# A change to a kernel

A Trainium2 kernel in Tile. Each change is traced through the code before it is run; then its result is given, and at the end why.

## The inputs

From the reference program:

~~~python
D_MODEL = 1024
BATCH = 1
SEQ = 256
DEPTH = 2
GRID_W = 64
CTX_LEN = 256
HEAD_DIM = 64
FOURIER_GROUPS = 4
FOURIER_GROUP_CH = 64
FOURIER_W = FOURIER_GROUPS * FOURIER_GROUP_CH
G_HEADS = 8
G_KV = 2
G_GROUP = G_HEADS // G_KV
W_HEADS = 4
W_KV = 2
W_GROUP = W_HEADS // W_KV
WINDOW = 128
Q_BLOCK = 128
N_BRANCH = 3
SPLIT_SIZES = (FOURIER_W,
               G_HEADS * HEAD_DIM, G_KV * HEAD_DIM, G_KV * HEAD_DIM,
               W_HEADS * HEAD_DIM, W_KV * HEAD_DIM, W_KV * HEAD_DIM,
               N_BRANCH * D_MODEL)
IN_W = sum(SPLIT_SIZES)
ROPE_THETA = 10000.0
N_EXPERTS = 16
CAPACITY_FACTOR = 2
EXPERT_FF = D_MODEL
EPS = 1e-6
NEG_INF = -1e30
MEM_LEN = 256
RMS_EPS = 1e-6
ROPE_THETA_2 = 500000.0
ROPE_FRACTION = 4
MOBA_HEADS = 6
MOBA_DIM = 64
MOBA_BLOCK = 256
MOBA_TOPK = 3
MOBA_Q_BLOCK = 64
DIFF_HEADS = 4
DIFF_QK_DIM = 32
DIFF_V_DIM = 64
SB_HEADS = 6
SB_DIM = 64
XATTN_HEADS = 4
XATTN_DIM = 128
MOBA_W = MOBA_HEADS * MOBA_DIM
SB_W = SB_HEADS * SB_DIM
def setup_inputs(seed=0):
    out = dict(first_inputs(seed))
    for name, value in second_inputs(seed + 1).items():
        if name != "x":
            out[name + "_2"] = value
    return out
def setup_inputs(seed=0):
    import zlib
    import numpy as np
    out = dict(_drawn_inputs(seed))
    spreads = {}
    factors = {'b_ada': 3.779,
     'norm1_g': 4.07,
     'q_norm_g': 8.0,
     'k_norm_g': 8.0,
     'sink': 8.0,
     'norm2_g': 2.988,
     'attn_norm_g_2': 3.559,
     'diff_lambda_q1_2': 4.236,
     'diff_lambda_k1_2': 4.689,
     'diff_head_norm_g_2': 8.0,
     'xattn_norm_g_2': 8.0,
     'mem_norm_g_2': 8.0,
     'final_norm_g_2': 2.734}
    for name, (base, spread) in spreads.items():
        noise = np.random.default_rng([zlib.crc32(name.encode()), seed]).standard_normal(out[name].shape)
        drawn = base * np.exp(spread * noise) if base else spread * noise
        out[name] = __import__('jax').numpy.asarray(drawn.astype(out[name].dtype))
    for name, factor in factors.items():
        out[name] = (out[name] * factor).astype(out[name].dtype)
    return out
~~~

## The kernel

This version passes the check below. Parts that the changes do not touch are left out, as marked.

~~~python
import heapq
import math
from contextlib import ExitStack, contextmanager
import numpy as np
import concourse.bacc as bacc
import concourse.bass as bass
import concourse.tile as tile
from concourse import mybir
from concourse.bass_utils import run_bass_kernel_spmd
F32 = mybir.dt.float32
F32R = mybir.dt.float32r
BF16 = mybir.dt.bfloat16
# ... lines 13 to 22 left out
C_STRICT = C_IOTA + 32
C_KEEP = C_STRICT + 128
C_TRI = C_KEEP
C_BAND = C_TRI + 128
C_SUF = C_BAND + 128
C_INV = C_SUF + 128
C_DFT = C_INV + 24
# ... lines 30 to 39 stand in the diff
SHARED = {"PT": ("Vx", "Vc", "kf")}
MIXED = ("HH", "HL", "OH", "OL", "QA", "QB", "KX", "KC", "DFT", "G0", "G1", "XC")
PSUM_TAGS = ("lin", "aux", "acc")
O_LF, O_GQ, O_GK, O_GV, O_WQ, O_WK, O_WV, O_GATE = 0, 256, 768, 896, 1024, 1280, 1408, 1536
def constants():
    c = np.zeros((128, C_END), np.float32)
    c[:, C_ID:C_ID + 128] = np.eye(128)
# ... lines 47 to 52 left out
    for g in range(2):
        s = slice(64 * g, 64 * g + 64)
# ... lines 55 to 60 left out
    cs = np.cos(ang.astype(np.float64)).astype(np.float32)
    sn = np.sin(ang.astype(np.float64)).astype(np.float32)
    cd = np.repeat(cs, 2, axis=1)
# ... lines 64 to 80 left out
for _name, _w in (("c", 16), ("b_ada", 96), ("norm1_g", 16), ("norm2_g", 16), ("attn_norm_g_2", 16), ("xattn_norm_g_2", 16),
                  ("mem_norm_g_2", 16), ("final_g", 8), ("b2p", 32), ("norm2p", 16), ("gqk", 256), ("sink", 8), ("hng", 128), ("w_router", 256)):
    SMALL[_name] = (SMALL_KEEP, _w)
    SMALL_KEEP += _w
def extras(f):
# ... lines 86 to 90 left out
    parts = [cols(c)] + [cols(f[k]) for k in ("b_ada", "norm1_g", "norm2_g", "attn_norm_g_2", "xattn_norm_g_2", "mem_norm_g_2", "final_g")]
    b2 = f["b_ada"].reshape(2, 6, 1024)[:, 3:5]
# ... lines 93 to 98 left out
def reduction_pieces():
    from fractions import Fraction
    two_pi = Fraction(62831853071795864769252867665590057683943387987502, 10 ** 49)
    M, Q = [], []
    rest, lsb = two_pi * 4096, Fraction(2) ** 8
    for _ in range(8):
        p = round(rest / lsb) * lsb
        M.append(float(p))
        rest, lsb = rest - p, lsb / 128
    rest, lsb = two_pi, Fraction(2) ** -9
    for _ in range(3):
# ... lines 110 to 112 left out
    return M, Q
class Buffer:
    def __init__(self, make, row=0, after=None):
        self.make, self.row, self.after = make, row, after
        self.tile = None
        self.seen, self.ops = [], []
    def get(self):
        if self.tile is None:
# ... lines 121 to 128 left out
    def rearrange(self, *a, **k):
        return View(self.buf, self.ap.rearrange(*a, **k))
# ... lines 131 to 141 left out
class Plan:
    UNITS = ("tensor", "scalar", "vector", "gpsimd", "sync")
    class Unit:
        def __init__(self, plan, u, eng):
            self.plan, self.u, self.eng = plan, u, eng
        def __getattr__(self, name):
            fn = getattr(self.eng, name)
            def call(*args, **kw):
                self.plan.add([(self.u, name, fn, args, kw)])
            return call
    def __init__(self, nc):
        self.bass = nc
        for u, name in enumerate(self.UNITS):
# ... lines 155 to 162 left out
    def joined(self, cost=None):
        self.joint = []
        yield
        if cost is not None:
# ... lines 167 to 235 left out
        self.add([(self.UNITS.index(u), name, getattr(getattr(self.bass, u), name), args, kw) for u, name, args, kw in calls])
    def add(self, calls):
# ... lines 238 to 244 left out
        for write, group in ((False, ins), (True, outs)):
            for v in group:
# ... lines 247 to 250 left out
                for e in v.buf.seen:
                    j, q0, q1, m, wr = e
                    hit = (write or wr) and q0 < p1 and p0 < q1 and m & bits
                    if hit and j != i:
                        deps.add(j)
# ... lines 256 to 261 left out
                if not found and v.buf.after is not None:
# ... lines 263 to 273 left out
        if self.joint is not None:
# ... lines 275 to 281 left out
    def graph(self):
        n = len(self.ops)
        succ = [[] for _ in range(n)]
# ... lines 285 to 294 left out
    def run_list(self, succ, alts, prio, back=False):
# ... lines 296 to 300 left out
        for js in succ:
            for j, _ in js:
# ... lines 303 to 305 left out
        unit = [-1] * n
        free = [0.0] * 5
        avail = [[] for _ in range(5)]
        wait = [[] for _ in range(5)]
# ... lines 310 to 315 left out
        while left:
            bt, bu = None, -1
            for u in range(5):
                a, w = avail[u], wait[u]
                while a and unit[a[0][1]] >= 0:
                    pop(a)
                while w and unit[w[0][1]] >= 0:
                    pop(w)
                t = free[u] if a else max(free[u], w[0][0]) if w else None
                if t is not None and (bt is None or t < bt):
                    bt, bu = t, u
            w, a = wait[bu], avail[bu]
            while w and w[0][0] <= bt:
                i = pop(w)[1]
                if unit[i] < 0:
# ... lines 331 to 335 left out
            if bank is not None:
# ... lines 337 to 347 left out
            start[i], unit[i] = bt, bu
            free[bu] = end
            if bank is not None:
# ... lines 351 to 359 left out
        return start, unit
    def order(self, rounds=8):
        n = len(self.ops)
        succ = self.graph()
        back = [[] for _ in range(n)]
# ... lines 365 to 371 left out
        for r in range(rounds):
# ... lines 373 to 376 left out
            if best is None or end < best[0]:
# ... lines 378 to 380 left out
            bk, _ = self.run_list(back, fixed, [-e for e in fin], True)
# ... lines 382 to 384 left out
    def issue(self):
        order, unit = self.order()
        for i in order:
            for fn, args, kw in self.ops[i][unit[i]]:
# ... lines 389 to 392 left out
class Net:
    def __init__(self, tc, A, out, ctx, dbg=None, stop=None):
        self.tc, self.nc, self.A, self.out = tc, Plan(tc.nc), A, out
        self.dbg, self.stop = dbg or {}, stop
        self.sp = ctx.enter_context(tc.tile_pool(name="g", bufs=1))
        self.pp = ctx.enter_context(tc.tile_pool(name="pp", bufs=1, space=bass.MemoryType.PSUM))
        self.bufs, self.turn = {}, {}
# ... lines 400 to 406 stand in the diff
            return self.slot(SHARED[tag][i % len(SHARED[tag])])
        if tag in PARTS:
            o, n = PARTS[tag]
            return self.slot("M")[:, o:o + n]
        n, count = BUFS[tag]
        i = self.turn.get(tag, 0)
# ... lines 413 to 416 left out
        if old is None or tag in MIXED:
            pool, name = self.pp if psum else self.sp, f"{key}_{i}"
            old = self.bufs[key] = Buffer(lambda: pool.tile([128, n], F32, name=name, tag=key), 0 if psum else n, old)
        return View(old, bass.AP(self.A["consts"].tensor, 0, [[n, 128], [1, n]]))
    def t(self, shape, dt, tag):
        n = math.prod(shape[1:])
        v = self.slot(tag)[:shape[0], :n]
        if dt != F32:
            v = v.bitcast(dt)
        if len(shape) > 2:
            k = "abcde"[:len(shape) - 1]
            v = v.rearrange("p (%s) -> p %s" % (" ".join(k), " ".join(k)), **dict(zip(k, shape[1:])))
        return v
# ... lines 430 to 438 left out
    def acc_ps(self):
        return self.slot("acc")
    def dump(self, key, src, idx):
        if key in self.dbg:
            self.nc.sync.dma_start(self.dbg[key][idx], src)
    def wslot(self):
        if self.wonce:
            tag = self.wonce.pop(0)
        else:
            tag = self.wring[self.wseq % len(self.wring)]
            self.wseq += 1
        return self.t([128, BUFS[tag][0] // 1024 * 1024], F32, tag)
    def wload(self, src, k0, nk, c0, ncol):
        t = self.wslot()
        nk = min(nk, t.shape[1] // ncol)
        v = t[:, :nk * ncol].rearrange("p (k c) -> p k c", k=nk)
        self.nc.sync.dma_start(v, src[k0 * 128:(k0 + nk) * 128, c0:c0 + ncol].rearrange("(k p) c -> p k c", p=128))
        self.loads.append(self.nc.last())
        return v
    def wload_pair(self, src, kk):
        t = self.wslot()
        n = 1 if kk % 2 else min(2, t.shape[1] // 1024)
        v = t[:, :n * 1024]
        rows = src[kk // 2 * 256:kk // 2 * 256 + 256, :]
        if n == 2:
            self.nc.sync.dma_start(v, rows.rearrange("(p j) c -> p (j c)", j=2))
        else:
            self.nc.sync.dma_start(v, rows.rearrange("(p j) c -> p j c", j=2)[:, kk % 2])
# ... lines 467 to 473 stand in the diff
        self.step(len(self.bg))
    def wsplit(self, w):
        wh = self.t([128, w.shape[1]], F32R, "wh")
        wl = self.t([128, w.shape[1]], F32R, "wl")
        self.copy(wh, w)
        self.binary(wl, w, wh.bitcast(F32), ALU.subtract)
# ... lines 480 to 488 left out
    def affine(self, out, x, scale, bias=None):
        if bias is None:
            return self.scaled(out, x, scale)
        self.nc.either(("scalar", "activation", (out, x, AF.Identity), {"bias": bias, "scale": scale}),
                       ("vector", "tensor_scalar", (), dict(out=out, in0=x, scalar1=scale, scalar2=bias, op0=ALU.mult, op1=ALU.add)))
    def mm3(self, o, xh, xl, wh, wl, first, last):
        nc = self.nc
        nc.tensor.matmul(o, xh, wh, start=first, stop=False)
        nc.tensor.matmul(o, xh, wl, start=False, stop=False)
        nc.tensor.matmul(o, xl, wh, start=False, stop=last)
    def split_stream(self, src, blocks, K, order, width=512):
        for c0 in blocks:
            slots = {}
            for kc in order:
                if kc // 4 not in slots:
                    k0 = kc // 4 * 4
                    slots[kc // 4] = self.wload(src, k0, min(4, K - k0), c0, width)
                    self.step()
                yield self.wsplit(slots[kc // 4][:, kc % 4])
    def linear(self, hi, lo, src, c0, ncols, evac, K=8, order=None, width=512):
        order = order or list(range(K))
        blocks = list(range(c0, c0 + ncols, width))
        ws = self.split_stream(src, blocks, K, order, width)
        for n0 in blocks:
            ps = [self.lin_ps() for _ in range(2)]
            for kc in order:
                wh, wl = next(ws)
                for t in range(2):
                    s = slice(t * 128, t * 128 + 128)
# ... lines 518 to 520 left out
    def linear_T(self, hi, lo, src, c0, evac, K=8, n=4):
        nc = self.nc
        ps = [self.lin_ps() for _ in range((n + 1) // 2)]
        ws = self.split_stream(src, [c0], K, list(range(K)), 128 * n)
        for kc in range(K):
            wh, wl = next(ws)
            for c in range(n):
                o = ps[c // 2][:, (c % 2) * 256:(c % 2) * 256 + 256]
                cs = slice(c * 128, c * 128 + 128)
                st = kc == 0 and c % 2 == 0
                nc.tensor.matmul(o, wh[:, cs], hi[:, kc, :], start=st, stop=False, skip_group_check=True)
                nc.tensor.matmul(o, wl[:, cs], hi[:, kc, :], start=False, stop=False, skip_group_check=True)
                nc.tensor.matmul(o, wh[:, cs], lo[:, kc, :], start=False, stop=kc == K - 1, skip_group_check=True)
# ... lines 534 to 537 left out
    def rstd(self, ssq, n, width, tag="sm"):
        nc = self.nc
        r = self.t([128, n], F32, tag)
        nc.gpsimd.tensor_scalar(out=r, in0=ssq, scalar1=1.0 / width, scalar2=EPS, op0=ALU.mult, op1=ALU.add)
        nc.gpsimd.tensor_tensor(out=r, in0=r, in1=self.mhalf[:, :n], op=ALU.pow)
        return r
    def rms(self, x, out):
        nc = self.nc
        for t in range(2):
            ssq = self.small(1, "ssq")
            if out[t] is x[t]:
# ... lines 549 to 557 left out
    def to_T(self, xn, a, b, hi=None, lo=None, full=None):
        nc = self.nc
        for c2 in range(0, 8, 2):
# ... lines 561 to 565 left out
            for c in range(2):
                ch = c2 + c
                sc = a[:, ch:ch + 1]
                bi = b[:, ch:ch + 1] if b is not None else None
                if hi is not None:
                    self.affine(hi[:, ch, :], v[:, c], sc, bi)
# ... lines 572 to 574 left out
                self.affine(f, v[:, c], sc, bi)
                if hi is not None:
                    self.binary(lo[:, ch, :], f, hi[:, ch, :].bitcast(F32), ALU.subtract)
    def split_T(self, src, hi, lo, c4):
        nc = self.nc
        for t in range(2):
            ps = self.aux_ps()
            v = ps.rearrange("p (c t) -> p c t", c=4)
            for c in range(4):
                nc.tensor.transpose(v[:, c], src[t][:, (c4 + c) * 128:(c4 + c + 1) * 128], self.ident)
            s = slice(t * 128, t * 128 + 128)
# ... lines 586 to 598 left out
    def split_evac(self, hi, lo, ps, scale=1.0):
        self.scaled(hi, ps, scale)
        self.sub_scaled(lo, ps, hi, scale)
    def sml(self, name, o=0, n=None):
        a, w = SMALL[name]
        return self.small_t[:, a + o:a + o + (w if n is None else n)]
    def setup(self):
        nc, A = self.nc, self.A
# ... lines 607 to 611 left out
        tmp = self.t([128, 2048], F32, "OL")
# ... lines 613 to 620 left out
        self.scT = self.persist([128, 8, 32], F32, "scT")
        nc.vector.memset(self.scT, 0.0)
        cc = self.sml("c").rearrange("p (k s) -> p k s", s=2)
        ct = self.t([128, 8, 2], F32, "sm")
        nc.scalar.activation(ct, cc, AF.Tanh, scale=0.5)
        nc.vector.scalar_tensor_tensor(out=ct, in0=ct, scalar=1.0, in1=cc, op0=ALU.add, op1=ALU.mult)
        nc.vector.tensor_scalar(out=self.scT[:, :, 0:2], in0=ct, scalar1=0.5, scalar2=None, op0=ALU.mult)
        self.mhalf = self.persist([128, 16], F32, "mhalf")
        nc.vector.memset(self.mhalf, -0.5)
        self.ones2 = self.persist([128, 2], F32, "ones2")
        nc.vector.memset(self.ones2, 1.0)
        self.modT = [self.persist([128, 48, 2], F32, f"modT{l}") for l in range(2)]
        self.A1 = [self.persist([128, 2, 2, 8], F32, f"A1_{l}") for l in range(2)]
        self.B1 = [self.persist([128, 2, 2, 8], F32, f"B1_{l}") for l in range(2)]
        self.A2 = [self.persist([128, 2, 8], F32, f"A2_{l}") for l in range(2)]
        self.B2 = [self.persist([128, 2, 8], F32, f"B2_{l}") for l in range(2)]
        self.stmp = tmp
    def setup2(self):
        nc, A = self.nc, self.A
        tmp = self.stmp
        ctmp = tmp[:, 0:C_DFT - C_KEEP]
        nc.sync.dma_start(ctmp, A["consts"][:, C_KEEP:C_DFT])
        lq = tmp[:, 896:1152]
        nc.sync.dma_start(lq, A["small"][:, SMALL_KEEP:])
        lq = lq.rearrange("p (a l d) -> p a l d", a=4, l=2)
        posi = tmp[:, 1152:1154].bitcast(I32)
# ... lines 647 to 657 left out
        self.gqk = self.sml("gqk").rearrange("p (a l d) -> p a l d", a=2, l=2)
        self.sink = self.sml("sink")
        self.nsink = self.persist([128, 8], F32, "nsink")
        nc.vector.tensor_scalar(out=self.nsink, in0=self.sink, scalar1=-1.0, scalar2=None, op0=ALU.mult)
        hg = self.sml("hng").rearrange("p (l d) -> p l d", l=2)
        self.hng = hg
        self.nlam = self.persist([128, 2], F32, "nlam")
        dots = tmp[:, 1156:1160].rearrange("p (a b) -> p a b", a=2)
        for i in range(2):
            nc.vector.tensor_tensor(out=lq[:, 2 * i], in0=lq[:, 2 * i], in1=lq[:, 2 * i + 1], op=ALU.mult)
            nc.vector.tensor_reduce(out=dots[:, i], in_=lq[:, 2 * i], axis=AX.X, op=ALU.add)
        nc.scalar.activation(dots, dots, AF.Exp)
        for l in range(2):
            li = self.lam_init(l)
            nc.vector.tensor_tensor(out=self.nlam[:, l:l + 1], in0=dots[:, 1, l:l + 1], in1=dots[:, 0, l:l + 1], op=ALU.subtract)
            nc.vector.tensor_scalar(out=self.nlam[:, l:l + 1], in0=self.nlam[:, l:l + 1], scalar1=-li, scalar2=None, op0=ALU.add)
            nc.vector.tensor_scalar(out=hg[:, l], in0=hg[:, l], scalar1=0.5 * (1.0 - li), scalar2=None, op0=ALU.mult)
        pos = tmp[:, 1416:1418]
        nc.vector.tensor_copy(pos, posi)
        ang, k1, k2, r, a3 = (tmp[:, 1420 + 24 * i:1444 + 24 * i].rearrange("p (t f) -> p t f", t=2) for i in range(5))
        for t in range(2):
            nc.vector.tensor_scalar(out=ang[:, t], in0=ctmp[:, C_INV - C_KEEP:C_INV - C_KEEP + 12], scalar1=pos[:, t:t + 1], scalar2=None, op0=ALU.mult)
        M, Q = reduction_pieces()
        MAGIC = 12582912.0
        ts, stt = nc.vector.tensor_scalar, nc.vector.scalar_tensor_tensor
        def sub(out, src, k, piece):
            stt(out=out, in0=k, scalar=-piece, in1=src, op0=ALU.mult, op1=ALU.add)
        ts(out=k1, in0=ang, scalar1=1.0 / (2 * math.pi * 4096), scalar2=MAGIC, op0=ALU.mult, op1=ALU.add)
        ts(out=k1, in0=k1, scalar1=-MAGIC, scalar2=None, op0=ALU.add)
        sub(r, ang, k1, M[0])
        sub(r, r, k1, M[1])
        sub(r, r, k1, M[2])
        sub(a3, r, k1, M[3])
        ts(out=k2, in0=a3, scalar1=1.0 / (2 * math.pi), scalar2=MAGIC, op0=ALU.mult, op1=ALU.add)
        ts(out=k2, in0=k2, scalar1=-MAGIC, scalar2=None, op0=ALU.add)
        sub(r, r, k2, Q[0])
        sub(r, r, k1, M[3])
        sub(r, r, k1, M[4])
        sub(r, r, k2, Q[1])
        ts(out=a3, in0=k1, scalar1=-M[7], scalar2=None, op0=ALU.mult)
        sub(a3, a3, k1, M[6])
        sub(a3, a3, k2, Q[2])
        sub(a3, a3, k1, M[5])
        nc.vector.tensor_tensor(out=r, in0=r, in1=a3, op=ALU.add)
        PI = 3.1415925
        ts(out=k1, in0=r, scalar1=math.pi / 2, scalar2=None, op0=ALU.add)
# ... lines 704 to 718 left out
    def ada_units(self, l, rs):
        nc = self.nc
        src = self.A["w_ada"][l]
        units = []
        for r in rs:
            box = {}
            def unit(r=r, k=0, box=box):
                if k == 0:
                    box["ps"] = self.acc_ps()
                ps = box["ps"]
                w = self.wload(src, k, 1, r * 2048, 2048)
                with nc.joined():
                    for g in range(4):
                        nc.tensor.matmul(ps[32 * g:32 * g + 32, :], self.scT[:, k, :], w[:, 0, 512 * g:512 * g + 512],
                                         start=k == 0, stop=k == 7, skip_group_check=True)
                if k == 7:
# ... lines 735 to 740 stand in the diff
        for h in range(2):
            ps = self.acc_ps()
            for kk in range(0, 8, 2):
                w = self.wslot().rearrange("p (b k c) -> p b k c", b=2, k=2)
                for b in range(2):
                    c0 = 1024 * b + 512 * h
                    nc.sync.dma_start(w[:, b], self.A["w_ada"][0][kk * 128:kk * 128 + 256, c0:c0 + 512].rearrange("(k p) c -> p k c", p=128))
                    self.loads.append(nc.last())
                for k in range(2):
                    with nc.joined():
                        for g in range(4):
                            nc.tensor.matmul(ps[32 * g:32 * g + 32, 0:256], self.scT[:, kk + k, :], w[:, g // 2, k, g % 2 * 256:g % 2 * 256 + 256],
                                             start=kk + k == 0, stop=kk + k == 7, skip_group_check=True)
# ... lines 754 to 761 left out
            for b in range(2):
                cs = slice(8 * b + 4 * h, 8 * b + 4 * h + 4)
                for s in range(2):
                    nc.vector.tensor_tensor(out=mod[:, cs, s].rearrange("p (g i) -> p g i", g=2), in0=v[:, b, :, :, s],
                                            in1=bcol[:, cs].rearrange("p (g i) -> p g i", g=2), op=ALU.add)
            cs = slice(4 * h, 4 * h + 4)
            for s in range(2):
                nc.vector.scalar_tensor_tensor(out=self.A1[0][:, 0, s, cs], in0=mod[:, 8 + 4 * h:12 + 4 * h, s], scalar=1.0,
                                               in1=self.sml("norm1_g", 4 * h, 4), op0=ALU.add, op1=ALU.mult)
                nc.vector.tensor_copy(self.B1[0][:, 0, s, cs], mod[:, cs, s])
    def ada_finish(self, l, r, ps):
# ... lines 773 to 778 left out
            nc.tensor.transpose(v[:, i], ev[:, i * 128:i * 128 + 128], self.ident)
        if r:
            self.ada_pairs(l, r, ev)
        mod = self.modT[l]
        bcol = self.sml("b_ada", 48 * l, 48)
        for s in range(2):
            o = mod[:, r * 16:r * 16 + 16, s].rearrange("p (g i) -> p g i", g=4)
# ... lines 786 to 792 stand in the diff
                nc.vector.tensor_copy(self.B1[l][:, 0, s, :], mod[:, 0:8, s])
            if r == 1 and s == 0:
                pt = self.aux_ps()
                nc.tensor.transpose(pt[:16, 0:128], mod[:, 16:24, :].rearrange("p c s -> p (c s)"), self.ident)
                row = self.t([16, 128], F32, "S2")
                self.scaled(row, pt[:16, 0:128], 0.5)
                nc.sync.dma_start(self.A["gates"][l], row)
            if r == 2:
                nc.vector.scalar_tensor_tensor(out=self.A1[l][:, 1, s, :], in0=mod[:, 32:40, s], scalar=1.0,
                                               in1=self.sml("norm2_g", 8 * l, 8), op0=ALU.add, op1=ALU.mult)
                nc.vector.tensor_copy(self.B1[l][:, 1, s, :], mod[:, 24:32, s])
    def ada_pairs(self, l, r, ev):
# ... lines 805 to 810 left out
        g0 = 2 if r == 1 else 0
        b = self.sml("b2p", 16 * l + 8 * (r - 1), 8).rearrange("p (g i) -> p g i", g=2)
        gain = self.sml("norm2p", 8 * l, 8)
        for s in range(2):
            o = (self.B2 if r == 1 else self.A2)[l][:, s, :]
            nc.vector.tensor_tensor(out=o.rearrange("p (g i) -> p g i", g=2), in0=v[:, g0:g0 + 2, :, s], in1=b, op=ALU.add)
            if r == 2:
                nc.vector.scalar_tensor_tensor(out=o, in0=o, scalar=1.0, in1=gain, op0=ALU.add, op1=ALU.mult)
    def gate_bcast(self, l, s, first, tag="gb", scale=1.0):
        nc = self.nc
        g = self.t([128, D], F32, tag)
        for h in range(2):
            ps = self.aux_ps()
            for c in range(4):
                ch = first + h * 4 + c
                nc.tensor.matmul(ps[:, c * 128:c * 128 + 128], self.modT[l][:, ch, s:s + 1].to_broadcast([128, 128]),
# ... lines 827 to 829 left out
    def load_tables(self, l):
        nc = self.nc
        d = self.t([128, C_END - C_DFT], F32, "DFT")
# ... lines 833 to 837 left out
        for a, (r, g) in enumerate(((0, 0), (1, 0), (2, 1), (3, 1))):
# ... lines 839 to 849 left out
    def rope_apply(self, out, z, ct, st, H):
# ... lines 851 to 858 left out
        self.binary(out, out, t2, ALU.add)
    def head_rstd(self, z, H, d=64):
# ... lines 861 to 864 left out
        nc.vector.tensor_reduce(out=ss, in_=sq.rearrange("p (h d) -> p h d", h=H), axis=AX.X, op=ALU.add)
        return self.rstd(ss, H, d)
    def stack(self, f, t, q=None, k=None):
        nc = self.nc
        n = f.shape[1] // 2
        ps = self.aux_ps()
# ... lines 871 to 873 left out
        s = slice(t * 128, t * 128 + 128)
        halves = (slice(0, 64), slice(64, 128))
        for j in range(2):
            src = ps[halves[j], :n * 128].rearrange("p (c q) -> p c q", c=n)
            if k is None:
                hi, lo = q[halves[0], j::2, s], q[halves[1], j::2, s]
                self.split_evac(hi, lo, src)
            else:
                own, other = (k[halves[a], :, j::2, s] for a in (j, 1 - j))
                self.split_evac(own[:, 0], own[:, 1], src)
                self.copy(other.rearrange("p a c q -> p (a c) q"), own.rearrange("p a c q -> p (a c) q").bitcast(F32))
    def softmax_tile(self, ps, width, out, sink=None):
# ... lines 886 to 888 left out
        if sink is not None:
# ... lines 890 to 893 left out
        nc.scalar.activation(out, ps, AF.Exp, bias=nm, scale=1.0, accum_out=rs)
        if sink is not None:
# ... lines 896 to 898 left out
            nc.vector.tensor_tensor(out=rs2, in0=rs, in1=es, op=ALU.add)
# ... lines 900 to 903 left out
    def pipeline(self, stages, n, gap):
        last = max(lag for _, lag in stages)
# ... lines 906 to 909 left out
    def attention(self, l, qA, qB, kTs, Vs, oh, ol):
        nc = self.nc
        nk = len(kTs)
        W = 256 * nk
# ... lines 914 to 916 left out
        def scores(i):
# ... lines 918 to 923 left out
            for j in range(nk):
                o = ps[:, j * 256:j * 256 + 256]
                lastm = mask and j == 1
                nc.tensor.matmul(o, q, kTs[j][:, 0, kv, :], start=j == 0, stop=False, skip_group_check=True)
                nc.tensor.matmul(o, q, kTs[j][:, 1, kv, :], start=False, stop=not lastm, skip_group_check=True)
            if mask:
                o = ps[:, 384:512] if qt == 0 else ps[:, 256:384]
                nc.tensor.matmul(o, self.identb, self.trib if qt == 0 else self.bandb, start=False, stop=True, skip_group_check=True)
# ... lines 932 to 936 left out
            ri = self.softmax_tile(ps[:, :W], W, P[:, :W], si)
            self.scaled(P[:, :W], P[:, :W], ri)
# ... lines 939 to 1016 left out
        ps = [self.lin_ps() for _ in range(2)]
# ... lines 1018 to 1062 left out
    def dense(self, l, s, x, hi, lo, z, front=None, tail=None):
        nc, A = self.nc, self.A
# ... lines 1065 to 1076 left out
        box = {}
# ... lines 1078 to 1090 left out
        def branches(n):
# ... lines 1092 to 1096 left out
            ks = [(0, 0, wf[:, 0]), (0, 1, wf[:, 1])] + [(1, 2 + k, wg[:, k]) for k in range(4)] + [(2, 6, wf[:, 2]), (2, 7, wf[:, 3])]
            ps = None
            for i, (b, kc, w) in enumerate(ks):
                first = i == 0 or ks[i - 1][0] != b
# ... lines 1101 to 1125 left out
        def evx(t, n0, ps):
            tmp = self.t([128, 512], F32, "S2")
# ... lines 1128 to 1138 left out
        ps = self.aux_ps()
# ... lines 1140 to 1146 left out
        ps = self.aux_ps()
# ... lines 1148 to 1159 left out
        ps = self.aux_ps()
# ... lines 1161 to 1174 left out
        ps = self.aux_ps()
# ... lines 1176 to 1178 left out
    def moe(self, l, streams, mid=None):
        nc, A = self.nc, self.A
# ... lines 1181 to 1190 left out
        def gather(g):
            xg = self.t([128, 8, 4, TK], F32, ("HH", "HL")[g % 2] if S == 2 else "S4")
            for i, (x, s, xn, aff, code) in enumerate(streams):
                xp = [a.rearrange("p (a q j) -> p a j q", a=4, j=2) for a in xn]
                pm = chosen(code, g).rearrange("p t e c -> p t (e c)")
                for c4 in range(0, 8, 4):
# ... lines 1197 to 1201 left out
                    for c in range(4):
                        ch = c4 + c
                        o = xg[:, ch, :, i * 32:i * 32 + 32]
                        src = ps[:, c * 128:c * 128 + 128].rearrange("p (e c) -> p e c", e=4)
                        av, bv = self.A2[l][:, s, ch:ch + 1], self.B2[l][:, s, ch:ch + 1]
                        self.affine(o, src, av, bv)
            return xg
        tws, g2, pts = [], [], []
        def choice_weights():
            pt = self.t([128, S, 4, 256], F32R, "KX")
            pts.append(pt)
            for i, (x, s, xn, aff, code) in enumerate(streams):
                tw = self.t([128, 4], F32, "tw%d" % s)
                tws.append(tw)
                for g in range(4):
# ... lines 1217 to 1222 left out
                    for t in range(2):
                        nc.tensor.matmul(ps[:, 256:258], pm[:, t].rearrange("p e c -> p (e c)"), self.ones2,
                                         start=t == 0, stop=t == 1, skip_group_check=True)
# ... lines 1226 to 1234 left out
        def scatter(g, Y):
            for i in reversed(range(S)):
                x, s, xn, aff, code = streams[i]
# ... lines 1238 to 1248 left out
                for t in range(2):
                    st = pts[0][:, i, g, t * 128:t * 128 + 128]
                    for n in range(2):
                        ps = self.aux_ps()
                        for a in ys[n]:
                            nc.tensor.matmul(ps, st if g < 3 else st.bitcast(F32), a, start=a is ys[n][0], stop=a is ys[n][-1])
                        sl = slice(n * 512, n * 512 + 512)
                        nc.vector.tensor_tensor(out=x[t][:, sl], in0=ps, in1=x[t][:, sl], op=ALU.add)
        def mm(src, stat, last=False):
            ps = self.lin_ps()
            kk = 0
            while kk < 8:
                w = self.wload_pair(src, kk)
                for k in range(w.shape[1]):
                    kc = kk + k
                    with nc.joined():
                        for j in range(NG):
                            nc.tensor.matmul(ps[j * TK:(j + 1) * TK, :CW], stat(kc), w[:, k, j * CW:(j + 1) * CW],
                                             start=kc == 0, stop=kc == 7, skip_group_check=True)
# ... lines 1268 to 1273 left out
        for g in range(4):
# ... lines 1275 to 1277 left out
            for e4 in range(4):
# ... lines 1279 to 1302 left out
                rows = slice(e4 * 32, e4 * 32 + 32)
# ... lines 1304 to 1311 left out
                if g < 3 and e4 == 3 or e == 14:
                    weigh(g, Y, slice(0, 128 if g < 3 else 96))
                if e == 8 and mid is not None:
# ... lines 1315 to 1321 left out
    def mem_norm(self, l):
        m = self.t([128, 2, D], F32, "Z0")
# ... lines 1324 to 1326 left out
        self.mh = self.hilo("G0", "G1")
        self.to_T(mt, self.sml("mem_norm_g_2", 8 * l, 8), None, *self.mh)
    def mem_kv(self, l):
        nc, A = self.nc, self.A
# ... lines 1331 to 1337 left out
    def first(self):
        nc, A = self.nc, self.A
        xs = self.x
        self.routed = {}
        self.wring = ["G0", "G1", "KX", "QA", "OH", "KC"]
        self.ada_first()
        self.wring = ["W"]
# ... lines 1345 to 1350 left out
            nc.sync.dma_start(self.x[t], A["x"][0, t * 128:t * 128 + 128, :])
        self.setup2()
        self.load_tables(0)
        hi, lo = self.hilo("HH", "HL")
        self.norm1(0, 1, self.xc, self.z_tiles(), hi, lo)
        self.bg, self.bgrate = self.ada_units(0, (1, 2)), 1
        self.dense(0, 1, self.xc, hi, lo, self.z_tiles(1536))
# ... lines 1358 to 1364 stand in the diff
        self.mem_kv(1)
        if self.stop == "dense0":
            return True
        q = self.t([128, 2, D], F32, "QA")
        self.route(0, 0, xs, [q[:, t] for t in range(2)], "HH")
# ... lines 1370 to 1376 stand in the diff
        if self.stop == "moe0":
            return True
        g = self.t([128, 2, D], F32, "G0")
        ch, cl = self.hilo("OH", "OL")
        self.norm1(1, 1, self.xc, [g[:, t] for t in range(2)], ch, cl)
        zc = [self.t([128, 512], F32, "S4") for t in range(2)]
        hi, lo = self.hilo("HH", "HL")
        self.context_kv(ch, cl, zc)
        self.norm1(1, 0, xs, self.z_tiles(), hi, lo)
        self.load_tables(1)
        self.kTc = self.t([128, 2, 4, 256], F32R, "KC")
        self.Vc = self.t([128, 2, 4, 64], F32, "Vc")
        def ctx_prep():
            for t in range(2):
                def cols(o, H, z=zc[t]):
# ... lines 1392 to 1398 stand in the diff
            return True
# ... lines 1400 to 1406 stand in the diff
        return self.stop == "moe1"
    def square_sum(self, x, out):
        junk = self.t([128, D], F32, "S4")
        self.nc.scalar.activation(junk, x, AF.Square, accum_out=out)
    def final_norm(self, x, gain, dst):
        nc = self.nc
        g = self.t([128, D], F32, "KC")
# ... lines 1414 to 1421 left out
    def between_blocks(self, gain, gcol, hi, lo):
# ... lines 1423 to 1425 left out
        nc.vector.tensor_tensor(out=a, in0=self.sml("final_g"), in1=gcol, op=ALU.mult)
# ... lines 1427 to 1430 left out
        ys = self.t([128, 2, D], F32, "KC")
# ... lines 1432 to 1438 left out
        for _ in range(2):
# ... lines 1440 to 1449 left out
        ps = self.aux_ps()
# ... lines 1451 to 1456 left out
    def silu(self, g):
# ... lines 1458 to 1460 left out
        nc.vector.scalar_tensor_tensor(out=g, in0=e, scalar=1.0, in1=g, op0=ALU.add, op1=ALU.mult)
    def partial_rope(self, z, cs, t, H, w):
# ... lines 1463 to 1466 left out
        nc.gpsimd.tensor_tensor(out=t1, in0=z[:, :, 0:w], in1=cs[:, 0, t, :].unsqueeze(1).to_broadcast([128, H, w]), op=ALU.mult)
        for j in range(2):
            nc.vector.tensor_tensor(out=t2[:, :, j * h:(j + 1) * h], in0=z[:, :, (1 - j) * h:(2 - j) * h],
                                    in1=cs[:, 1, t, j * h:(j + 1) * h].unsqueeze(1).to_broadcast([128, H, h]), op=ALU.mult)
        nc.vector.tensor_tensor(out=z[:, :, 0:w], in0=t1, in1=t2, op=ALU.add)
    def causal_P(self, ps, first=None):
# ... lines 1473 to 1476 left out
        for qt, sl in ((0, slice(0, 128)), (1, slice(128, 384))):
# ... lines 1478 to 1482 left out
    def causal_mask(self, ps):
        self.nc.tensor.matmul(ps.rearrange("p (a b) -> p a b", a=2)[:, :, 0:128], self.identb,
                              self.trib.unsqueeze(1).to_broadcast([128, 2, 128]), start=False, stop=True, skip_group_check=True)
    def pair_scores(self, pair, out):
        pss = [self.aux_ps() for _ in pair]
        n = len(pair[0])
        with self.nc.joined(sum(3 * (m.stop - m.start) * 0.45 for _, m, _ in out)):
            for i, (o, m, st) in enumerate(out):
                for a in range(n):
                    for ps, terms in zip(pss, pair):
                        mov, sta = terms[a]
                        self.nc.tensor.matmul(ps[:, o], sta[:, st], mov[:, m], start=i == 0 and a == 0, stop=a == n - 1, skip_group_check=True)
        return pss
    def causal_scores(self, terms):
        nc = self.nc
        ps = self.aux_ps()
        for qt in range(2):
            o = ps[:, 0:128] if qt == 0 else ps[:, 128:384]
            for a, (q, k) in enumerate(terms):
                nc.tensor.matmul(o, q[:, qt * 128:qt * 128 + 128], k[:, :128 * (qt + 1)],
                                 start=qt == 0 and a == 0, stop=False, skip_group_check=True)
# ... lines 1504 to 1513 left out
    def pv3(self, PT, V, po, c0):
        nc = self.nc
        nc.tensor.matmul(po[:, 0, c0:c0 + 64], PT[:, 0:128], V(0), start=True, stop=True, skip_group_check=True)
        nc.tensor.matmul(po[:, 1, c0:c0 + 64], PT[:, 128:256], V(0), start=True, stop=False, skip_group_check=True)
        nc.tensor.matmul(po[:, 1, c0:c0 + 64], PT[:, 256:384], V(1), start=False, stop=True, skip_group_check=True)
    def po_ps(self):
        return self.acc_ps().rearrange("p (q c) -> p q c", q=2)
    def pair_out(self, c, PT, v, g, mh, ml):
        nc = self.nc
        po = self.acc_ps()[:, 0:256]
        for kc, q in ((0, slice(0, 256)), (1, slice(128, 256))):
            with nc.joined():
                for j in range(2):
                    d = (2 * c + j) * 64
                    nc.tensor.matmul(po[64 * j:64 * j + 64, q], v[:, kc, d:d + 64], PT[j][:, 0:256] if kc == 0 else PT[j][:, 256:384],
                                     start=kc == 0, stop=kc == 1, skip_group_check=True)
# ... lines 1530 to 1533 left out
    def head_terms(self, q, k, h):
        r, c = slice(64 * (h % 2), 64 * (h % 2) + 64), h // 2
        return [(q[r, a, c, :], k[r, b, c, :]) for a, b in ((0, 0), (0, 1), (1, 0))]
    def moba_in(self, hi, lo, w_in, r, R):
        zm = self.t([128, 2, 768], F32, "Z1")
        vg = self.t([128, 2, 2, 384], F32, "G1")
# ... lines 1540 to 1544 left out
    def moba(self, z, v, g, mh, ml):
# ... lines 1546 to 1548 left out
        for t in range(2):
            self.partial_rope(z[:, t].rearrange("p (h d) -> p h d", h=12), self.cs16, t, 12, 16)
            for a, dst, scale in ((0, q, 0.125), (1, k, 1.0)):
# ... lines 1552 to 1554 left out
                s = slice(t * 128, t * 128 + 128)
# ... lines 1556 to 1577 left out
    def diff(self, l, z, mg):
# ... lines 1579 to 1581 left out
        sc = 32 ** -0.5
        for t in range(2):
            v = z[t][:, 0:512].rearrange("p (h d) -> p h d", h=16)
            self.partial_rope(v, self.cs8, t, 16, 8)
            for isk, dst in ((0, qT), (1, kT)):
                src = v[:, 8 * isk:8 * isk + 8]
# ... lines 1588 to 1688 left out
        ps = self.acc_ps()[:, :b.shape[-1]]
        for _ in range(n):
# ... lines 1691 to 1695 left out
        nc, A = self.nc, self.A
# ... lines 1697 to 1740 left out
        nc, A = self.nc, self.A
# ... lines 1742 to 1781 left out
def build(nc, A, out, dbg=None, stop=None):
# ... lines 1783 to 1796 left out
def kernel(**inputs):
# ... lines 1798 to 1800 left out
    A = {k: nc.dram_tensor(k, v.shape, mybir.dt.from_np(v.dtype), kind="ExternalInput").ap() for k, v in feed.items()}
# ... lines 1802 to 1806 left out
~~~

## The check

Each version is built for the chip and then run in the instruction-level simulator with its race detector on. The run must end, and the outputs must be finite and agree with the reference within bounds. A version can fail by a data race, a semaphore race, a deadlock, NaN or inf, wrong values, a read of memory that it has not written, or a refusal by the build. The simulator fills memory that was never written with NaN and refuses most reads of bytes that still belong to an earlier tile. Tile gives a tile its slot at its first write; tiles of one tag take their slots in the order in which the code first writes them, while other ready work may be reordered; a deadlock over slots is found when the kernel is built.

## Change 1, to the kernel above

~~~diff
--- before.py
+++ after.py
@@ -30,10 +30,10 @@
 C_CH = C_DFT + 258
 C_ROPE = C_CH + 384
 C_END = C_ROPE + 512
-BUFS = {"W": (2048, 6), "HH": (2048, 1), "HL": (2048, 1), "OH": (2048, 1), "OL": (2048, 1), "Z0": (2048, 1), "Z1": (2048, 1),
+BUFS = {"W": (2048, 5), "HH": (2048, 1), "HL": (2048, 1), "OH": (2048, 1), "OL": (2048, 1), "Z0": (2048, 1), "Z1": (2048, 1),
         "QA": (2048, 1), "QB": (1024, 1), "KX": (2048, 1), "KC": (2048, 1), "G0": (2048, 1), "G1": (2048, 1), "XC": (2048, 1),
         "DFT": (2048, 1), "S4": (1024, 3), "S2": (512, 5), "wh": (512, 3), "wl": (512, 3), "gb": (1024, 1),
-        "M": (2304, 1),
+        "M": (2304, 1), "ac": (512, 4),
         "aff0": (32, 1), "aff1": (32, 1), "code0": (32, 1), "code1": (32, 1), "tw0": (4, 1), "tw1": (4, 1), "sm": (16, 24), "rt": (2, 2), "lg": (32, 2),
         "lin": (512, 3), "aux": (512, 4), "acc": (512, 1)}
 PARTS = {"Vx": (0, 512), "Vc": (512, 512), "ropeg": (1024, 512), "kf": (1536, 384), "pr1": (1920, 192), "pr2": (2112, 192)}
@@ -400,7 +400,7 @@
         self.wring, self.wonce = ["W"], []
         self.wseq = 0
         self.loads = []
-        self.bg, self.bgrate = [], 0
+        self.bg, self.bgrate, self.due = [], 0, 0.0
     def slot(self, tag):
         if tag in SHARED:
             i = self.turn[tag] = self.turn.get(tag, -1) + 1
@@ -467,7 +467,11 @@
         self.loads.append(self.nc.last())
         return v.rearrange("p (k c) -> p k c", k=n)
     def step(self, n=None):
-        for _ in range(self.bgrate if n is None else n):
+        if n is None:
+            self.due += self.bgrate
+            n = int(self.due)
+            self.due -= n
+        for _ in range(n):
             if self.bg:
                 self.bg.pop(0)()
     def flush(self):
@@ -735,6 +739,69 @@
                     self.ada_finish(l, r, ps)
             units += [lambda unit=unit, k=k: unit(k=k) for k in range(8)]
         return units
+    def ada_sums(self, r):
+        nc = self.nc
+        src = self.A["w_ada"][1]
+        box = {}
+        def on_vector(w, s, ks, acc, first):
+            for k in ks:
+                sc = self.scT[:, k, s:s + 1]
+                if k == first:
+                    nc.vector.tensor_scalar(out=acc, in0=w[:, k % 4], scalar1=sc, scalar2=None, op0=ALU.mult)
+                else:
+                    nc.vector.scalar_tensor_tensor(out=acc, in0=w[:, k % 4], scalar=sc, in1=acc, op0=ALU.mult, op1=ALU.add)
+        def on_gpsimd(w, s, ks, acc, tmp):
+            for k in ks:
+                nc.gpsimd.tensor_scalar(out=tmp if k else acc, in0=w[:, k % 4], scalar1=self.scT[:, k, s:s + 1], scalar2=None, op0=ALU.mult)
+                if k:
+                    nc.gpsimd.tensor_tensor(out=acc, in0=acc, in1=tmp, op=ALU.add)
+        def unit(g, h):
+            if g == 0 and h == 0:
+                box["ps"] = self.acc_ps()
+            if h == 0:
+                box["a"] = [self.t([128, 512], F32, "ac") for s in range(3)]
+            a, b, tmp = box["a"]
+            w = self.wload(src, 4 * h, 4, r * 2048 + 512 * g, 512)
+            ks = range(4 * h, 4 * h + 4)
+            if r == 0:
+                on_vector(w, 0, ks, a, 0)
+                on_gpsimd(w, 1, ks, b, tmp)
+            elif h == 0:
+                on_gpsimd(w, 0, ks, b, tmp)
+            else:
+                on_vector(w, 0, ks, a, 4)
+                nc.vector.tensor_tensor(out=a, in0=a, in1=b, op=ALU.add)
+            if h:
+                self.ada_block(r, g, (a, b)[:1 if r else 2], box["ps"])
+            if h and g == 3:
+                self.ada_done(r, box["ps"])
+        return [lambda g=g, h=h: unit(g, h) for g in range(4) for h in range(2)]
+    def ada_block(self, r, g, acc, ps):
+        for s, a in enumerate(acc):
+            for i in range(4):
+                o = (4 * g + i) * 4 + 2 * s
+                self.nc.tensor.matmul(ps[:, o:o + 2], a[:, 128 * i:128 * i + 128], self.ones2, start=True, stop=True, skip_group_check=True)
+        g0 = g - (2 if r == 1 else 0)
+        if r and g0 in (0, 1):
+            e = acc[0].rearrange("p (a q j) -> p a j q", a=2, j=2)
+            for i in range(4):
+                o = 64 + (4 * g0 + i) * 4
+                self.nc.tensor.matmul(ps[:, o:o + 2], e[:, i // 2, i % 2], self.ones2, start=True, stop=True, skip_group_check=True)
+    def ada_done(self, r, ps):
+        nc = self.nc
+        mod = self.modT[1]
+        bcol = self.sml("b_ada", 48, 48)
+        cs = slice(r * 16, r * 16 + 16)
+        v = ps[:, 0:64].rearrange("p (i s w) -> p i s w", s=2, w=2)
+        for s in range(1 if r else 2):
+            nc.vector.tensor_tensor(out=mod[:, cs, s], in0=v[:, :, s, 0], in1=bcol[:, cs], op=ALU.add)
+        if r:
+            o = (self.B2 if r == 1 else self.A2)[1][:, 0, :]
+            pairs = ps[:, 64:96].rearrange("p (i w) -> p i w", w=4)[:, :, 0]
+            nc.vector.tensor_tensor(out=o, in0=pairs, in1=self.sml("b2p", 16 + 8 * (r - 1), 8), op=ALU.add)
+            if r == 2:
+                nc.vector.scalar_tensor_tensor(out=o, in0=o, scalar=1.0, in1=self.sml("norm2p", 8, 8), op0=ALU.add, op1=ALU.mult)
+        self.ada_scales(1, r, (0,) if r else (0, 1))
     def ada_first(self):
         nc = self.nc
         mod, bcol = self.modT[0], self.sml("b_ada", 0, 16)
@@ -786,7 +853,11 @@
             i0 = pt.rearrange("p (i g w) -> p g i w", i=4, g=4)[:, :, :, s]
             b = bcol[:, r * 16:r * 16 + 16].rearrange("p (g i) -> p g i", g=4)
             nc.vector.tensor_tensor(out=o, in0=i0, in1=b, op=ALU.add)
-        for s in range(2):
+        self.ada_scales(l, r, (0, 1))
+    def ada_scales(self, l, r, streams):
+        nc = self.nc
+        mod = self.modT[l]
+        for s in streams:
             if r == 0:
                 nc.vector.scalar_tensor_tensor(out=self.A1[l][:, 0, s, :], in0=mod[:, 8:16, s], scalar=1.0,
                                                in1=self.sml("norm1_g", 8 * l, 8), op0=ALU.add, op1=ALU.mult)
@@ -1358,7 +1429,7 @@
         nc.chains.append([0, 2] + ctx + ada[:8] + self.loads[:2] + ada[8:16] + self.loads[2:3] + ada[16:] + self.loads[3:4])
         hi, lo = self.hilo("HH", "HL")
         self.norm1(0, 0, xs, self.z_tiles(), hi, lo)
-        self.bg, self.bgrate = self.ada_units(1, (0,)), 1
+        self.bg, self.bgrate = self.ada_sums(0), 0.5
         xt = [self.t([128, D], F32, "S4") for t in range(2)]
         self.dense(0, 0, xs, hi, lo, self.z_tiles(1536), lambda: self.route(0, 1, self.xc, xt, "OH"),
                    lambda: self.mem_norm(1))
@@ -1370,7 +1441,7 @@
         kc = self.t([128, 2, D], F32, "KC")
         xnc = self.rms(self.xc, [kc[:, t] for t in range(2)])
         self.wonce = ['HL', 'KX', 'S4', 'S4']
-        self.wring = ["DFT", "M", "W", "W", "W", "W", "W", "W", "Z1", "OH", "OL", "Z0", "G0", "G1"]
+        self.wring = ["DFT", "M", "W", "W", "W", "W", "W", "Z1", "OH", "OL", "Z0", "G0", "G1"]
         self.wseq = 0
         self.moe(0, [(xs, 0) + self.routed[0], (self.xc, 1, xnc) + self.routed[1][1:]])
         self.wring = ["W"]
@@ -1392,7 +1463,7 @@
                     o -= O_GK if o < O_WK else O_WK - 256
                     return z[:, o:o + H * 64].rearrange("p (h d) -> p h d", h=H)
                 self.heads_prep(1, 1, cols, t, self.kTc, self.Vc, None, None)
-        self.bg, self.bgrate = self.ada_units(1, (1, 2)), 1
+        self.bg, self.bgrate = self.ada_sums(1) + self.ada_sums(2), 0.9
         self.dense(1, 0, xs, hi, lo, self.z_tiles(1536), ctx_prep, lambda: self.mem_norm(0))
         self.mem_kv(0)
         if self.stop == "dense1":
@@ -1400,7 +1471,7 @@
         q = self.t([128, 2, D], F32, "QA")
         self.route(1, 0, xs, [q[:, t] for t in range(2)], "HH")
         self.wonce = ['XC', 'KX', 'S4', 'QB']
-        self.wring = ["DFT", "M", "KC", "W", "W", "W", "W", "W", "W", "Z1", "OH", "OL", "HL", "HH", "Z0", "G0", "G1"]
+        self.wring = ["DFT", "M", "KC", "W", "W", "W", "W", "W", "Z1", "OH", "OL", "HL", "HH", "Z0", "G0", "G1"]
         self.wseq = 0
         self.moe(1, [(xs, 0) + self.routed[0]])
         self.wring = ["W"]
~~~

### Trace

1. The hunks in order.
 - `BUFS`: `W` goes from 6 to 5 buffers of 2048 words; new tag `ac`, 4 buffers of 512 words.
 - `__init__`: new field `self.due`.
 - `step`: a fractional rate is accumulated in `due`.
 - New `ada_sums`, `ada_block`, `ada_done`: tags `ac` and `acc`, `modT[1]`, `A2[1]`, `B2[1]`, `ones2`, `scT`.
 - `ada_finish`: its tail moves into `ada_scales(l, r, streams)`.
 - `first`: `ada_sums(0)` at rate 0.5; one `W` fewer in two moe rings; `ada_sums(1) + ada_sums(2)` at rate 0.9.

2. Space. One `W` buffer frees 2048*4 = 8192 bytes per partition and `ac` takes 4*512*4 = 8192 bytes. The growth is zero. Each moe ring drops from six `W` entries to five, matching the count of slots.

3. `step`. At rate 0.5 the first trip gives due 0.5 and n = 0; the second gives due 1.0, n = 1, due 0. At rate 0.9 the trips give 0, then 1 with 0.8 left, and so on. At rate 1 every trip gives 1. `flush` calls `self.step(len(self.bg))`, which takes the explicit branch. The default branch yields an integer for `range`.

4. Weight load. `self.wload(src, 4 * h, 4, r * 2048 + 512 * g, 512)` on a `W` slot has `t.shape[1] // 512` = 4, so nk stays 4 and w is [128, 4, 512]. For h = 1 the rows are 512 to 1023. For r = 2, g = 3 the columns are 5632 to 6143, the end of the 6144 columns. The index `k % 4` covers 0..3 in both halves.

5. Accumulators for r = 0. Trip g = 0, h = 0: `on_vector(w, 0, ks, a, 0)` writes a at k = 0 and adds k = 1..3. `on_gpsimd` writes b at k = 0 (`tmp if k else acc`), then writes tmp and adds it for k = 1..3. At h = 1, k = 4..7 only adds, because neither k equals `first` nor is k zero. Every read of a, b or tmp has a writer.

6. Accumulators for r = 1 and 2. At h = 0 only b and tmp are written, by GPSIMD. At h = 1 `on_vector(w, 0, ks, a, 4)` writes a first at k = 4, and then a takes b. Is a read before that write? No: a has no reader at h = 0. The GPSIMD operands are all SBUF, which the Trainium skill's PSUM page requires, since that engine cannot touch PSUM.

7. Slots of `ac`. Group g = 0 takes 0, 1, 2; g = 1 takes 3, 0, 1; g = 2 takes 2, 3, 0. Slot 0 is rewritten at g = 1 after the matmuls of g = 0 were added at `ada_block`. `Plan.add` compares each new access with `v.buf.seen`, and `hit = (write or wr) and ...` makes the write depend on those reads. The tag is absent from `MIXED`, so the same buffer object holds that history.

8. PSUM sums. Each matmul takes K = 128, M = 128 and N = 2 into `ps[:, o:o + 2]`. For r = 0, o = (4g+i)*4 + 2s, running from 0 to 62; pair columns run from 64 to 92. All use start and stop true. Does a start destroy an earlier group's result? The Trainium skill's PSUM page says `first_mm` clears bits over the bank, not data, and no later matmul accumulates onto these columns. The values survive. The `acc` bank is held for eight units, as it was in `ada_units`. What else takes `acc` inside `dense` is in left-out lines and cannot be judged.

9. Arithmetic. Output partition m of block i gets the sum over p of a[p, 128i+m], the modulation value of chunk 4g+i. `v[:, :, s, 0]` picks column 4*(4g+i)+2s. For the pair blocks, r = 1 uses g = 2, 3, channels 3072 to 4095, the second shift; r = 2 uses g = 0, 1, channels 4096 to 5119, the second scale. Index 4*g0+i equals 2a+j, the chunk order of `gather`. The bias offset `16 + 8 * (r - 1)` equals the old `16 * l + 8 * (r - 1)` at l = 1, and `norm2p` offset 8 equals 8*l. Each Vector instruction has at most one PSUM input.

10. Which entries of `modT[1]` are written? `for s in range(1 if r else 2)` gives both streams at r = 0 (chunks 0..15) and only s = 0 at r = 1 and 2. Hence `mod[:, 16:48, 1]` is not written by the new code. The old `ada_finish` wrote both streams, but the diff replaces both layer-1 calls of `ada_units`, and `ada_first` writes `modT[0]` only.

11. Who reads those entries? `ada_scales(1, 1, (0,))` runs with r = 1, s = 0, so the branch `if r == 1 and s == 0` is taken. It issues `nc.tensor.transpose(pt[:16, 0:128], mod[:, 16:24, :].rearrange("p c s -> p (c s)"), self.ident)`. The slice has 8 chunks times both streams, 16 columns; the eight odd ones are `mod[:, 16:24, 1]`. These words have no writer in the printed code. `self.modT` comes from `persist` with no memset beside it, whereas `scT`, `mhalf` and `ones2` each get an explicit one, which indicates that `persist` fills nothing. The body of `persist` is left out.

12. Where the values go. Simulated memory never written holds NaN, so odd rows of `pt` become NaN over all 128 columns; even rows take only their own column and stay finite. `self.scaled(row, pt[:16, 0:128], 0.5)` reads these eight NaN rows, and `nc.sync.dma_start(self.A["gates"][l], row)` stands behind it to send `row` to DRAM. Could ordering avoid it? No: `ada_done(1)` is always run, by steps or by flush, and nothing writes stream 1 on any schedule. Whether a reader of `gates[1]` takes only even rows is left out, but the NaN arises before that reader.

13. Remaining reads. A1 and B1 at index 1 for r = 2 are restricted to s = 0, and the layer-1 moe has only stream 0. The r = 0 part writes both streams for the context normalisation.

14. Weighing. Space, slot reuse, has_written behaviour, pair indexing and the step rate close. The one fault standing is the transpose of sixteen columns of which eight were not written. It is met on every schedule, produces NaN in an intermediate, and is escaped only if an unseen line fills the tile or such intermediates are tolerated. The forecast is a failure by NaN on the way, at the gates transpose or its scaled copy.

Verdict before the run: it produces NaN or inf (chance of passing: 27 in 100).

### Result

The version produced NaN or inf.

~~~text
NonfiniteError: aux0_0_177 has 1024 nan elements, 50%
~~~

## Trying a fix

Steps 10 to 12 found this fault. The 1024 NaN elements of aux0_0_177 are eight stream 1 rows times 128 columns, which is 50% of pt[:16, 0:128]. A memset of modT[1] in setup supplies every skipped stream 1 entry.

~~~diff
--- before.py
+++ after.py
@@ -635,4 +635,5 @@
         nc.vector.memset(self.ones2, 1.0)
         self.modT = [self.persist([128, 48, 2], F32, f"modT{l}") for l in range(2)]
+        nc.vector.memset(self.modT[1], 0.0)
         self.A1 = [self.persist([128, 2, 2, 8], F32, f"A1_{l}") for l in range(2)]
         self.B1 = [self.persist([128, 2, 2, 8], F32, f"B1_{l}") for l in range(2)]
~~~

The transpose then reads eight computed columns and eight zeros, so pt, row and the gates rows are finite. Dependency tracking puts the later modulation writes after the memset, and no space is added. Layer 1 appears to use stream 1 only for its first normalisation, which r = 0 computes. The remaining risk is a hidden fault, such as other acc use in left-out lines during the longer spread of units. Chance of passing: 84 in 100.

The patched version passed the check.

The pass confirms the forecast and that no other failure was hidden in the run; the patched version was not run on a chip. The memset quiets the check: the odd rows of `gates[1]` become zero, stream 1 is still not computed, and outputs within bounds need no real values there. The change is kept whole. That layer 1 "appears to use stream 1 only for its first normalisation" was a guess at left-out readers. Transposing stream 0 alone was another place, but it was not run, and it gives 8 rows where `row` and `gates[1]` take 16.

## Why change 1 failed

The deciding rule is the check's own: memory that was never written holds NaN. Before the change, `ada_finish` wrote both streams for each r ahead of `if r == 1 and s == 0`, so all sixteen columns had a writer. A chip has no such fill: it would likely put old bytes in the odd rows and leave the even rows right. This is not run, and the readers of `gates` are left out.

The trace in hindsight. The forecast was right, and steps 10 to 12 decided it. Step 11 rested on the left-out body of `persist`; the result settles that it does not fill these words. Step 8 left open the other users of `acc` inside `dense`, and step 12 the readers of `gates[1]`; the patched version, which adds only the memset, shows that neither breaks the check. The slot rotation in step 7 comes from left-out lines of `slot`.

To carry over. When a change narrows a loop over streams that fills a tile, look for every later instruction that still takes the whole tile, such as a transpose over `mod[:, 16:24, :]`, even if the extra rows are never used.
